# A change to a kernel

A Trainium2 kernel in raw Bass. Each change is traced through the code before it is run; then its result is given, and at the end why.

## The inputs

From the reference program:

~~~python
D_MODEL = 1024
BATCH = 1
SEQ = 256
DEPTH = 2
N_MIXERS = 2
N_ATTN_LAYERS = (DEPTH + 1) // 2
N_GDN_LAYERS = DEPTH // 2
D_FF = 2816
NORM_EPS = 1e-6
ATTN_Q_HEADS = 16
ATTN_KV_HEADS = 4
ATTN_HEAD_DIM = 64
ATTN_GROUP = ATTN_Q_HEADS // ATTN_KV_HEADS
WINDOW = 128
ATTN_BLOCK = 128
ROPE_DIM = ATTN_HEAD_DIM // 4
ROPE_THETA = 500000.0
ATTN_Q_W = ATTN_Q_HEADS * ATTN_HEAD_DIM
ATTN_KV_W = ATTN_KV_HEADS * ATTN_HEAD_DIM
ATTN_IN = ATTN_Q_W + 2 * ATTN_KV_W
GDN_HEADS = 8
GDN_DK = 128
GDN_DV = 128
GDN_CONV = 4
GDN_CHUNK = 64
GDN_QK_W = GDN_HEADS * GDN_DK
GDN_V_W = GDN_HEADS * GDN_DV
GDN_CONV_W = 2 * GDN_QK_W + GDN_V_W
GDN_IN = GDN_CONV_W + GDN_V_W + 2 * GDN_HEADS
kernel_name = "hybrid_swa_sink_gdn_macaron"
_drawn_inputs = setup_inputs
def setup_inputs(seed: int = 0) -> dict:
    key = jax.random.key(seed)
    ks = jax.random.split(key, 24)
    f32 = jnp.float32
    def nrm(k, shape, fan_in):
        return jax.random.normal(k, shape, f32) * (fan_in ** -0.5)
    def gain(k, shape):
        return 1.0 + 0.05 * jax.random.normal(k, shape, f32)
    x = jax.random.normal(ks[0], (BATCH, SEQ, D_MODEL), f32)
    positions = (jnp.arange(SEQ, dtype=jnp.int32)[None, :]
                 + jax.random.randint(ks[1], (BATCH, 1), 0, 4096, dtype=jnp.int32))
    dt = jnp.exp(jax.random.uniform(ks[17], (N_GDN_LAYERS, GDN_HEADS), f32, np.log(1e-3), np.log(1e-1)))
    return {
        "x": x,
        "positions": positions,
        "ffn1_norm": gain(ks[2], (DEPTH, D_MODEL)),
        "ffn1_w_gate_up": nrm(ks[3], (DEPTH, D_MODEL, 2 * D_FF), D_MODEL),
        "ffn1_w_down": nrm(ks[4], (DEPTH, D_FF, D_MODEL), D_FF),
        "mix_norm": gain(ks[5], (DEPTH, D_MODEL)),
        "ffn2_norm": gain(ks[6], (DEPTH, D_MODEL)),
        "ffn2_w_gate_up": nrm(ks[7], (DEPTH, D_MODEL, 2 * D_FF), D_MODEL),
        "ffn2_w_down": nrm(ks[8], (DEPTH, D_FF, D_MODEL), D_FF),
        "attn_w_in": nrm(ks[9], (N_ATTN_LAYERS, D_MODEL, ATTN_IN), D_MODEL),
        "attn_b_in": 0.02 * jax.random.normal(ks[10], (N_ATTN_LAYERS, ATTN_IN), f32),
        "attn_sinks": jax.random.normal(ks[11], (N_ATTN_LAYERS, ATTN_Q_HEADS), f32),
        "attn_w_out": nrm(ks[12], (N_ATTN_LAYERS, ATTN_Q_W, D_MODEL), ATTN_Q_W),
        "attn_b_out": 0.02 * jax.random.normal(ks[13], (N_ATTN_LAYERS, D_MODEL), f32),
        "gdn_w_in": nrm(ks[14], (N_GDN_LAYERS, D_MODEL, GDN_IN), D_MODEL),
        "gdn_conv_w": nrm(ks[15], (N_GDN_LAYERS, GDN_CONV, GDN_CONV_W), GDN_CONV),
        "gdn_A_log": jnp.log(jax.random.uniform(ks[16], (N_GDN_LAYERS, GDN_HEADS), f32, 1.0, 16.0)),
        "gdn_dt_bias": dt + jnp.log(-jnp.expm1(-dt)),
        "gdn_norm_w": gain(ks[18], (N_GDN_LAYERS, GDN_DV)),
        "gdn_w_out": nrm(ks[19], (N_GDN_LAYERS, GDN_V_W, D_MODEL), GDN_V_W),
        "final_norm": gain(ks[20], (D_MODEL,)),
    }
def setup_inputs(seed=0):
    import zlib
    import numpy as np
    out = dict(_drawn_inputs(seed))
    spreads = {}
    factors = {'gdn_norm_w': 2.681}
    for name, (base, spread) in spreads.items():
        noise = np.random.default_rng([zlib.crc32(name.encode()), seed]).standard_normal(out[name].shape)
        drawn = base * np.exp(spread * noise) if base else spread * noise
        out[name] = __import__('jax').numpy.asarray(drawn.astype(out[name].dtype))
    for name, factor in factors.items():
        out[name] = (out[name] * factor).astype(out[name].dtype)
    return out
~~~

## The kernel

This version passes the check below. Parts that the changes do not touch are left out, as marked.

~~~python
from contextlib import ExitStack
import numpy as np
import concourse.bass as bass
from concourse import mybir
ALU = mybir.AluOpType
ACT = mybir.ActivationFunctionType
F32 = mybir.dt.float32
F32R = mybir.dt.float32r
BF16 = mybir.dt.bfloat16
I32 = mybir.dt.int32
AX = mybir.AxisListType.X
P = 128
D = 1024
SEQ = 256
TT = SEQ // P
KT = D // P
# ... lines 17 to 19 left out
EPS = 1e-6
# ... lines 21 to 24 left out
HQ, HKV, DH = 16, 4, 64
# ... lines 26 to 29 left out
GH, DK = 8, 128
HG = 4
NG = GH // HG
CONV = 4
# ... lines 34 to 36 left out
FFN_UNITS = GU_UNITS + DOWN_UNITS
ATT_IN_UNITS, OUT_UNITS = 6, D // (2 * P)
GDN_IN_UNITS = 4 * NG * 2
U_FFN = [0] * 4
U_FFN[0] = 0
U_ATT = U_FFN[0] + FFN_UNITS
U_ATT_OUT = U_ATT + ATT_IN_UNITS
U_FFN[1] = U_ATT_OUT + OUT_UNITS
U_FFN[2] = U_FFN[1] + FFN_UNITS
U_GDN = U_FFN[2] + FFN_UNITS
U_GDN_OUT = U_GDN + GDN_IN_UNITS
# ... lines 48 to 54 stand in the diff
NORM_ROWS, CONV_ROWS = 2 * 3 * KT, CONV * 3 * D // P
def norm_col(e, kt):
    return (e % 3) * 2 * KT + (e // 3) * KT + kt
def quarters(e):
    if e == 6:
# ... lines 60 to 62 left out
RESIDUAL_UNIT = [U_ATT, U_FFN[1], U_FFN[2], U_GDN, U_FFN[3], U_END]
PHASE_UNIT = [U_FFN[0], U_ATT, U_FFN[1], U_FFN[2], U_GDN, U_FFN[3]]
# ... lines 65 to 88 left out
HI_STEP = [i + 6 for i in OUT_LAST]
LO_STEP = [i + 7 for i in OUT_LAST]
BIAS_STEP = 14
PIECE_STEP = {6: 0, 7: 4, 8: 8, 9: 12}
OUT_PARTS = {11: [(0, 1, 0, 0)], 12: [(0, 1, 0, 1)], 13: [(0, 1, 1, 0)], 14: [(0, 1, 1, 1)],
# ... lines 94 to 106 stand in the diff
ROUND = 12582912.0
PI_BELOW = 3.1415925
INV_FREQ = THETA ** (-np.arange(0, 2 * ROT, 2, dtype=np.float32) / (2 * ROT))
def build(nc, x, positions, ffn1_norm, ffn1_w_gate_up, ffn1_w_down, mix_norm, ffn2_norm,
          ffn2_w_gate_up, ffn2_w_down, attn_w_in, attn_b_in, attn_sinks, attn_w_out, attn_b_out,
# ... lines 112 to 114 left out
    with ctx:
        def sb(name, shape, dt=F32, where=ctx):
            return where.enter_context(nc.sbuf_tensor(name, shape, dt))
        def sem(name):
            return ctx.enter_context(nc.semaphore(name))
        sb("to_grid_0", [P, 96])
        x_sb = sb("x_sb", [P, TT, D])
        xT_hi = sb("xT_hi", [P, KT, SEQ], F32R)
        xT_lo = sb("xT_lo", [P, KT, SEQ], F32R)
# ... lines 124 to 126 left out
        y_sb = sb("y_sb", [P, TT, D])
# ... lines 128 to 130 left out
        conv_cols = sb("conv_cols", [P, CONV_ROWS])
# ... lines 132 to 139 left out
        with ExitStack() as ffn_mem:
            hT_hi = sb("hT_hi", [P, DFF // P * SEQ], F32R, ffn_mem)
# ... lines 142 to 175 left out
        with ExitStack() as gdn_mem:
            g_oT_hi = sb("g_oT_hi", [P, KT, SEQ], F32R, gdn_mem)
            g_oT_lo = sb("g_oT_lo", [P, KT, SEQ], F32R, gdn_mem)
            cT = [sb(f"{n}_T", [P, HG, SEQ], F32, gdn_mem) for n in "qkv"]
            v_beta = sb("v_beta", [P, TT, HG, DK], F32, gdn_mem)
# ... lines 181 to 189 left out
            gates = sb("gates", [P, 10, TT, GH], F32, gdn_mem)
            sc = sb("sc", [P, 14, TT, HG], F32, gdn_mem)
# ... lines 192 to 198 left out
            with ExitStack() as late:
                Lm = [sb(f"Lm{t}", [P, HG, P], F32, late) for t in range(TT)]
                A_odd = [[sb(f"A_odd{t}_{b}", [P, HG * P // 2], F32, late) for b in LEVELS] for t in range(TT)]
                Y = [sb(f"Y{t}", [P, HG, P], F32, late) for t in range(TT)]
                X = [sb(f"X{t}", [P, HG, P], F32, late) for t in range(TT)]
                XT = [sb(f"XT{t}", [P, HG, P], F32, late) for t in range(TT)]
            AT = [y_sb[:, t, D // 2:D].rearrange("p (h n) -> p h n", h=HG) for t in range(TT)]
            X_of = [[X[t], Lm[t]] for t in range(TT)]
        bank = [ctx.enter_context(nc.psum_tensor(f"bank{i}", [P, BANK], F32)) for i in range(8)]
# ... lines 208 to 293 left out
        conv_sum = sem("conv_sum")
        conv_ready = sem("conv_ready")
        z_silu = sem("z_silu")
        z_ready = sem("z_ready")
        g_fill = sem("g_fill")
# ... lines 299 to 309 stand in the diff
        cum_ready = sem("cum_ready")
        cum_stored = sem("cum_stored")
        R_loaded = [sem(f"R_loaded{t}") for t in range(TT)]
        decay_masked = sem("decay_masked")
        decay_diff = sem("decay_diff")
        decay_exp = sem("decay_exp")
        KK_psum = sem("KK_psum")
        QK_psum = sem("QK_psum")
        A_ready = sem("A_ready")
# ... lines 319 to 375 left out
        def _(sp):
# ... lines 377 to 414 left out
            def load_R(g):
                if g:
                    sp.wait_ge(g_fill, FILLS_G * (g - 1) + FILL_O + TT)
                else:
                    sp.wait_ge(cum_stored, 16)
                for t in range(TT):
                    r = cum_dram[t * GH + HG * g:t * GH + HG * (g + 1), :].rearrange("(o h) n -> o (h n)", o=1)
                    sp.dma_start(Lm[t][:].rearrange("p h n -> p (h n)"),
                                 r.broadcast_to([P, HG * P])).then_inc(R_loaded[t], 16)
# ... lines 424 to 462 left out
        def _(pool):
            steps = [0]
            def after(ins):
                steps[0] += 1
                ins.then_inc(pool_step, 1)
                pool.wait_ge(pool_step, steps[0])
# ... lines 469 to 493 left out
            for t in range(TT):
                pool.wait_ge(q_biased, TT + t + 1)
                rotate(y_sb[:, t, BANK:D].rearrange("p (h d) -> p h d", d=DH), t, BANK // DH).then_inc(q_rot, 1)
                pool.wait_ge(q_rot, TT + t + 1)
            pool.wait_ge(unit_done, U_GDN)
# ... lines 499 to 522 left out
            for g in range(NG):
# ... lines 524 to 530 left out
                for t in range(TT):
                    pool.wait_ge(decay_exp, TT * g + t + 1)
                    pool.affine_select(Lm[t][:], Lm[t][:], pattern=[[0, HG], [-1, P]], compare_op=ALU.is_ge,
                                       fill=0.0, base=0, channel_multiplier=1).then_inc(decay_masked, 1)
                for t in range(TT):
                    pool.wait_ge(A_ready, TT * g + t + 1)
                    after(pool.tensor_tensor(first_halves(t, 0), even_odd(Y[t][:], 0),
                                             even_odd(level1[:].unsqueeze(1).broadcast_to([P, HG, P]), 0), ALU.mult))
                    pool.tensor_tensor(first_halves(t, 0), first_halves(t, 0),
                                       even_odd(ident[:].unsqueeze(1).broadcast_to([P, HG, P]), 0),
                                       ALU.add).then_inc(X_first, 1)
                for n, b in enumerate(LEVELS):
                    for t in range(TT):
                        pool.wait_ge(g_evac_act, EVACS_G * g + 2 + t + 1)
                        pool.tensor_copy(A_odd[t][n][:].rearrange("p (n b) -> p n b", b=b),
                                         block_columns(AT[t].rearrange("p h n -> p (h n)"), b, 1)).then_inc(A_packed, 1)
                for n, b in enumerate(LEVELS):
                    x, y = n % 2, (n + 1) % 2
                    for t in range(TT):
# ... lines 550 to 553 left out
                        if n == 0:
                            pool.wait_ge(X_odd, TT * g + t + 1)
                            pool.wait_ge(g_fill, FILLS_G * g + FILL_AQK + t + 1)
# ... lines 557 to 570 left out
        def _(act):
# ... lines 572 to 589 left out
            def square(e, t, src, junk):
                act.activation(junk, src, ACT.Square, accum_out=ssq[:, t:t + 1]).then_inc(ssq_ready, 1)
            def root(n, cols=slice(0, TT)):
                act.wait_ge(inv_ready, n)
                act.activation(rstd[:, cols], inv_ms[:, cols], ACT.Sqrt).then_inc(rstd_ready, 1)
            def enter_hi(e, ns=range(4)):
                for n in ns:
                    t, half = quarters(e)[n]
                    act.wait_ge(xT_psum, 4 * e + n + 1)
                    for j in range(4):
                        kt = 4 * half + j
                        z = act.activation(xT_hi[:, kt, t * P:(t + 1) * P], enter_bank(e, n, j), ACT.Copy,
                                           scale=norm_cols[:, norm_col(e, kt):norm_col(e, kt) + 1])
# ... lines 603 to 610 left out
            def gate_chunk(f, j, i, before):
                u, c = U_FFN[f] + 2 * j, NCH * f + j
                act.wait_ge(unit_done, u + 2 + 4 * i)
                for t in range(TT):
                    if c >= 2 or looped(i):
                        act.wait_ge(h_ready, 2 * (c - 2) + t + 1 + 4 * i)
                    act.activation(silu_g[j % 2][:, t, :], bank[gu_banks(j)[t]][:, 0:FC], ACT.Silu,
                                   scale=rstd[:, t:t + 1]).then_inc(silu_ready, 1)
# ... lines 619 to 623 left out
            def ffn(f):
# ... lines 625 to 642 left out
                if f == 0:
                    act.wait_ge(cols_psum, 2)
                    act.activation(conv_cols[:], bank[5][:, 0:CONV_ROWS], ACT.Copy).then_inc(conv_cols_ready, 1)
# ... lines 646 to 670 left out
            for j in range(4):
                act.activation(xT_hi[:, j, 0:P], bank[FIRST_BANKS[j]][:, 0:P], ACT.Copy,
                               scale=norm_cols[:, norm_col(0, j):norm_col(0, j) + 1]).then_inc(
# ... lines 674 to 681 left out
            act.dma_start(b_out[:], attn_b_out[0:1, :].broadcast_to([P, D])).then_inc(a_loaded, 16)
# ... lines 683 to 688 left out
            def att_evac(f, dst, src):
                act.wait_ge(a_fill, f + 1)
                act.activation(dst, src, ACT.Copy).then_inc(a_evac, 1)
# ... lines 692 to 702 left out
            for s in range(STEPS + 3):
# ... lines 704 to 709 left out
                if s < len(ITEMS):
# ... lines 711 to 716 left out
                    for h in range(2):
                        z = act.activation(pr[:, h, 0:keys], bank[6 + s % 2][:, h * keys:(h + 1) * keys], ACT.Exp,
                                           scale=DH ** -0.5, bias=sm_nmax[:, s, h:h + 1],
                                           accum_out=sm_sum[:, s, h:h + 1])
                    z.then_inc(exp_done, 1)
                for n in range(len(OUTS)):
                    if s == SINK_STEP[n]:
                        act.wait_ge(off_ready, n + 1)
                        act.activation(sm_sink[:, 4 * n:4 * n + 4, :], sm_off[:, 4 * n:4 * n + 4, :],
                                       ACT.Exp).then_inc(sink_done, 1)
# ... lines 727 to 744 left out
            act.wait_ge(unit_done, U_GDN)
            act.dma_start(wba[:], gdn_w_in[0].rearrange("(t p) n -> p t n", p=P)[:, :, 4 * D:4 * D + 2 * GH]
# ... lines 747 to 749 left out
            act.dma_start(norm_w[:], gdn_norm_w[0:1, :].broadcast_to([P, DK])).then_inc(g_loaded, 16)
            split_hi(U_GDN + RING - 1)
# ... lines 752 to 757 left out
            act.activation(wba_hi[:, :, 0:2 * GH], wba[:], ACT.Copy).then_inc(wba_hi_ready, 1)
            def conv_products(g, part):
                n = 4 * g + part
                if g and part == 0:
                    split_hi(U_GDN + 2 * n + 4)
# ... lines 763 to 770 stand in the diff
                    if not g or part:
                        split_hi(U_GDN + 2 * n + 4)
# ... lines 773 to 784 stand in the diff
                act.wait_ge(g_fill, FILLS_G * g + f + 1)
                act.activation(dst, bank[4 + f % 2][:].rearrange("p (h n) -> p h n", h=HG),
                               ACT.Copy).then_inc(g_evac_act, 1)
            def copy(ready, value, dst, b, signal):
                act.wait_ge(ready, value)
                act.activation(dst, bank[b][:].rearrange("p (h n) -> p h n", h=HG), ACT.Copy).then_inc(signal, 1)
            for g in range(NG):
                def b_and_a():
                    act.wait_ge(ba_psum, 1)
                    act.activation(ba_T[:], bank[6][:, 0:SEQ], ACT.Copy).then_inc(ba_ready, 1)
                def k_scaled():
                    act.wait_ge(k_scales, g + 1)
                    for h in range(HG):
                        z = act.activation(k_dec[:, h, :], bank[4][:, h * DK:(h + 1) * DK], ACT.Copy,
                                           scale=gates[:, 4, 0, HG * g + h:HG * g + h + 1])
                    z.then_inc(g_evac_k, 1)
                    for h in range(HG):
# ... lines 802 to 809 stand in the diff
                conv_silu(g, 0)
                if g == 0:
                    act.wait_ge(gate_dve, GATE_6)
                    act.activation(gates[:, 7], gates[:, 0], ACT.Exp, scale=-1.0).then_inc(gate_act, 1)
                    act.activation(gates[:, 8], gates[:, 6], ACT.Exp).then_inc(gate_act, 1)
                    act.activation(head_vec[:, 2, :], head_vec[:, 0, :], ACT.Exp).then_inc(gate_act, 1)
                    act.wait_ge(gate_act, 3)
                    act.activation(gates[:, 9], gates[:, 8], ACT.Ln, bias=1.0).then_inc(gate_act, 1)
                    act.wait_ge(cum_psum, 1)
                    act.activation(cum_T[:], bank[3][0:TT * GH, 0:P], ACT.Copy).then_inc(cum_ready, 1)
                    act.wait_ge(cum_ready, 1)
# ... lines 821 to 840 stand in the diff
                act.wait_ge(unit_done, U_GDN + 8 * (g + 1))
                for t in range(TT):
                    if g:
                        act.wait_ge(O_final, TT * g)
                    act.activation(y_sb[:, t, 0:HG * DK].rearrange("p (h n) -> p h n", h=HG), bank[t][:].rearrange("p (h n) -> p h n", h=HG),
                                   ACT.Silu, scale=rstd[:, t:t + 1]).then_inc(z_silu, 1)
                for t in range(TT):
                    act.wait_ge(g_fill, FILLS_G * g + FILL_XO + t + 1)
                    act.activation(XT[t][:, 0:2, :], bank[4 + t][:, 0:2 * P].rearrange("p (h n) -> p h n", h=2),
                                   ACT.Copy).then_inc(g_evac_act, 1)
                conv_silu(g, 2)
                for t in range(TT):
                    g_copy(g, FILL_AQK + t, AqkT[t][:])
                nl = len(LEVELS)
                for n in range(1, nl):
# ... lines 856 to 859 left out
                    if n <= TT:
                        t = n - 1
                        act.wait_ge(g_fill, FILLS_G * g + FILL_V + t + 1)
                        for h in range(HG):
                            z = act.activation(v_beta[:, t, h, :], bank[4 + t][:, h * DK:(h + 1) * DK], ACT.Copy,
                                               scale=sc[:, 4, t, h:h + 1])
                        z.then_inc(g_evac_act, 1)
                for t in range(TT):
                    g_copy(g, FILL_X + t, XT[t][:])
                copy(U_psum, TT * g + 1, Y[0][:], U_BANK[0], U_ready)
# ... lines 870 to 875 stand in the diff
                    for h in range(HG):
                        z = act.activation(AT[t][:, h, :], Lm[t][:, h, :], ACT.Square, accum_out=sc[:, 8, t, h:h + 1])
                    z.then_inc(O_ssq, 1)
                act.wait_ge(o_inv, g + 1)
                act.activation(sc[:, 7], sc[:, 11], ACT.Sqrt).then_inc(o_root, 1)
                split_hi(U_GDN + 8 * g + 10)
                for t in range(TT):
                    act.wait_ge(g_fill, FILLS_G * g + FILL_O + t + 1)
# ... lines 884 to 886 left out
                split_hi(U_GDN + 8 * g + 11)
# ... lines 888 to 890 left out
            act.activation(spare[:], norm_cols[:, 0:1], ACT.Sqrt)
            def final_square(t, half):
                act.wait_ge(resid_ready, 4 * 5 + 2 * t + half + 1)
                act.activation(silu_g[half][:].rearrange("p t n -> p (t n)"), x_sb[:, t, half * BANK:(half + 1) * BANK], ACT.Square,
                               accum_out=ssq_half[:, t, half:half + 1]).then_inc(ssq_ready, 1)
            def final_scale(t, half):
# ... lines 897 to 899 left out
                act.activation(y_sb[:, t, at], y_sb[:, t, at], ACT.Copy,
                               scale=rstd[:, t:t + 1]).then_inc(y_ready[t][half], 1)
# ... lines 902 to 912 left out
        def _(dve):
            steps = [0]
            def after(ins):
                steps[0] += 1
                ins.then_inc(vec_step, 1)
                dve.wait_ge(vec_step, steps[0])
            def split_lo(u0, i=0):
                dve.wait_ge(hi_ready, u0 + 1 + 4 * i)
                dve.tensor_tensor(w_lo[u0 % RING][:], w_raw[u0 % RING][:], w_hi[u0 % RING][:].bitcast(F32),
                                  ALU.subtract).then_inc(split_ready, 1)
            def parts_lo(u0):
                for j in range(4):
# ... lines 925 to 929 left out
                    dve.tensor_tensor(w_lo[u0][:, at], w_raw[u0][:, at], w_hi[u0][:, at].bitcast(F32),
                                      ALU.subtract).then_inc(part_split if j < 3 else split_ready, 1)
# ... lines 932 to 942 left out
            def residual(e, n, factor):
# ... lines 944 to 949 left out
                dve.scalar_tensor_tensor(x_sb[:, t, half * BANK:(half + 1) * BANK], bank[acc[t][half]][:],
                                         factor, x_sb[:, t, half * BANK:(half + 1) * BANK],
                                         ALU.mult, ALU.add).then_inc(resid_ready, 1)
# ... lines 953 to 968 left out
            def inverse_rms(count, cols=slice(0, TT)):
                dve.wait_ge(ssq_ready, count)
                after(dve.tensor_scalar(mean_sq[:, cols], ssq[:, cols], 1.0 / D, EPS, ALU.mult, ALU.add))
                dve.reciprocal(inv_ms[:, cols], mean_sq[:, cols]).then_inc(inv_ready, 1)
            def hT_lo_part(f, j, i):
                dve.wait_ge(hT_hi_ready, NCH * f + j + 1 + 2 * i)
                at = bass.ds((j + 2 * i) * BANK, BANK)
                dve.tensor_tensor(hT_lo[:, at], bank[4 + j % 2][:], hT_hi[:, at].bitcast(F32),
                                  ALU.subtract).then_inc(hT_lo_ready, 1)
# ... lines 978 to 1056 left out
            for j in range(4):
# ... lines 1058 to 1070 left out
                dve.tensor_tensor(w_lo[0][:, at], w_raw[0][:, at], w_hi[0][:, at].bitcast(F32),
                                  ALU.subtract).then_inc(first_split if j < 3 else split_ready, 1)
# ... lines 1073 to 1104 left out
            def q_bias(c, tiles=range(TT)):
# ... lines 1106 to 1109 left out
                for t in tiles:
                    dve.scalar_tensor_tensor(y_sb[:, t, c * BANK:(c + 1) * BANK], bank[ATT_BANKS[1 + c][t]][:], rstd[:, t:t + 1],
                                             b_in[:, c * BANK:(c + 1) * BANK], ALU.mult,
                                             ALU.add).then_inc(q_biased, 1)
# ... lines 1114 to 1118 left out
            for s in range(STEPS + 4):
# ... lines 1120 to 1127 left out
                for n, (c, t) in enumerate(OUTS):
                    four = slice(4 * n, 4 * n + 4)
                    if s == OFF_STEP[n]:
                        dve.wait_ge(max_ready, s + 1)
                        dve.tensor_tensor(sm_off[:, four, :], sm_nmax[:, four, :],
                                          sink[:, 8 * c:8 * c + 8].rearrange("p (i h) -> p i h", h=2),
                                          ALU.add).then_inc(off_ready, 1)
# ... lines 1135 to 1146 left out
                if BIAS_STEP <= s < BIAS_STEP + 4:
# ... lines 1148 to 1151 left out
                    dve.tensor_tensor(x_sb[:, t, at], x_sb[:, t, at], b_out[:, at], ALU.add).then_inc(bias_added, 1)
# ... lines 1153 to 1157 left out
                for n, (c, t) in enumerate(OUTS):
                    if s == LO_STEP[n]:
                        dve.wait_ge(o_hi_ready, n + 1)
                        dst = slice(t * P, (t + 1) * P)
                        dve.tensor_tensor(a_oT_lo[:, 4 * c:4 * c + 4, dst],
                                          bank[2 * c + t][:].rearrange("p (k n) -> p k n", k=4),
                                          a_oT_hi[:, 4 * c:4 * c + 4, dst].bitcast(F32),
                                          ALU.subtract).then_inc(o_lo_ready, 1)
            for d in range(OUT_UNITS - 2):
                split_lo(U_ATT_OUT + d + RING)
# ... lines 1168 to 1172 left out
            split_lo(U_GDN + RING - 1)
            dve.wait_ge(wba_hi_ready, 1)
            dve.tensor_tensor(wba_lo[:, :, 0:2 * GH], wba[:], wba_hi[:, :, 0:2 * GH].bitcast(F32),
                              ALU.subtract).then_inc(wba_ready, 1)
            def conv_scale(g, part):
                dve.wait_ge(rows_ready, 1)
                dve.wait_ge(unit_done, U_GDN + 2 * (4 * g + part) + 2)
                for b in range(2):
                    u = bank[CONV_BANKS[g][part][b]][:].rearrange("p (h n) -> p h n", h=2)
                    dve.tensor_tensor(u, u, rstd_rows[:].rearrange("p t n -> p (t n)").unsqueeze(1).broadcast_to(
# ... lines 1183 to 1197 stand in the diff
                            after(z)
                if part < 2 and split:
                    split_lo(U_GDN + 2 * n + 4)
                    if n:
                        split_lo(U_GDN + 2 * n + 5)
            def split_lo_part(u0, j):
                at = slice(j * BANK, (j + 1) * BANK)
                dve.wait_ge(hi_ready, u0 + 1)
                dve.tensor_tensor(w_lo[u0 % RING][:, at], w_raw[u0 % RING][:, at], w_hi[u0 % RING][:, at].bitcast(F32),
                                  ALU.subtract).then_inc(g_piece_lo if j < 3 else split_ready, 1)
# ... lines 1208 to 1211 left out
            def o_lo(g):
                for t in range(TT):
                    dve.wait_ge(o_hi_ready, 4 + TT * g + t + 1)
                    dst = slice(t * P, (t + 1) * P)
                    dve.tensor_tensor(g_oT_lo[:, HG * g:HG * (g + 1), dst],
                                      bank[4 + t][:].rearrange("p (h n) -> p h n", h=HG),
                                      g_oT_hi[:, HG * g:HG * (g + 1), dst].bitcast(F32),
                                      ALU.subtract).then_inc(o_lo_ready, 1)
            gsteps = [0]
            for g in range(NG):
                hs = slice(HG * g, HG * (g + 1))
                if g:
# ... lines 1224 to 1232 stand in the diff
                    ba = bank[7][:, 0:TT * P].rearrange("p (t c) -> p t c", t=TT)
                    for t in range(TT):
                        gate(dve.scalar_tensor_tensor(gates[:, 5, t], ba[:, t, GH:2 * GH], rstd[:, t:t + 1],
                                                      head_vec[:, 1, :], ALU.mult, ALU.add))
                    for t in range(TT):
                        last = gate(dve.tensor_scalar(gates[:, 0, t], ba[:, t, 0:GH], rstd[:, t:t + 1], None, ALU.mult))
                    dve.wait_ge(gate_dve, last)
                    assert gate(dve.scalar_tensor_tensor(
                        gates[:, 6], gates[:, 5], -1.0, gates[:, 5], ALU.mult, ALU.min)) == GATE_6
                    dve.wait_ge(gate_act, 4)
                    dve.wait_ge(gate_dve, gate(dve.tensor_scalar(gates[:, 7], gates[:, 7], 1.0, None, ALU.add)))
                    gate(dve.reciprocal(gates[:, 0], gates[:, 7]))
                    dve.wait_ge(gate_dve, gate(dve.scalar_tensor_tensor(
                        gates[:, 6], gates[:, 5], 0.0, gates[:, 9], ALU.max, ALU.add)))
                    assert gate(dve.scalar_tensor_tensor(
                        gates[:, 1], gates[:, 6], -1.0, head_vec[:, 2, :].unsqueeze(1).broadcast_to([P, TT, GH]),
                        ALU.mult, ALU.mult)) == GATE_G
                    split_lo(U_GDN + 5)
                    dve.wait_ge(dec_psum, 2)
                    sums = bank[2][:, 0:2 * TT * GH].rearrange("p (s t h) -> p s t h", s=2, t=TT)
                    dve.wait_ge(gate_dve, gate(dve.tensor_copy(gates[:, 2], sums[:, 0])))
# ... lines 1254 to 1294 stand in the diff
                                      Lm[t][:].rearrange("p h n -> p (h n)"), ALU.mult).then_inc(Aqk_ready, 1)
                nl = len(LEVELS)
                for n, b in enumerate(LEVELS):
                    for t in range(TT):
                        dve.wait_ge(Y_psum, TT * (nl * g + n) + t + 1)
                        dve.tensor_tensor(Y[t][:, 0:2, :],
# ... lines 1301 to 1303 left out
                    if n < 4:
                        split_lo_part(U_GDN + 8 * g + 8, n)
                    x, y = n % 2, (n + 1) % 2
                    for t in range(TT):
                        dve.wait_ge(Z_psum, TT * (nl * g + n) + t + 1)
                        dve.tensor_tensor(next_halves(X_of[t][y], b, 0), by_next(half_of(X_of[t][x], 0), b),
                                          by_next(bank[Z_BANK[t]][:, 0:2 * P], b), ALU.subtract).then_inc(X_ready, 1)
                split_lo(U_GDN + 8 * g + 9)
                dve.wait_ge(O_psum, TT * g + 1)
                dve.tensor_copy(Lm[0][:].rearrange("p h n -> p (h n)"), bank[O_BANK[0]][:]).then_inc(O_ready, 1)
                dve.wait_ge(QS_psum, g + 1)
                for h in range(HG):
                    z = dve.tensor_scalar(Lm[1][:, h, :], bank[QS_BANK][:, h * P:(h + 1) * P],
                                          gates[:, 3, 1, HG * g + h:HG * g + h + 1], None, ALU.mult)
                z.then_inc(QS_ready, 1)
                dve.wait_ge(QS_ready, g + 1)
                dve.wait_ge(O_psum, TT * g + 2)
# ... lines 1321 to 1326 stand in the diff
                after(dve.tensor_scalar(sc[:, 10], sc[:, 10], EPS, None, ALU.add))
                dve.reciprocal(sc[:, 11], sc[:, 10]).then_inc(o_inv, 1)
                dve.wait_ge(o_root, g + 1)
                after(dve.tensor_tensor(sc[:, 10], sc[:, 7], sc[:, RHO], ALU.mult))
                for t in range(TT):
                    dve.wait_ge(z_ready, TT * g + t + 1)
                    for h in range(HG):
                        z = dve.scalar_tensor_tensor(Lm[t][:, h, :], Lm[t][:, h, :], sc[:, 10, t, h:h + 1],
                                                     y_sb[:, t, h * DK:(h + 1) * DK], ALU.mult, ALU.mult)
                    z.then_inc(O_final, 1)
                for n in range(10, 12):
                    split_lo(U_GDN + 8 * g + n)
            o_lo(NG - 1)
            for d in range(OUT_UNITS - 2):
                split_lo(U_GDN_OUT + d + RING)
# ... lines 1342 to 1348 left out
            def final_first_mean(t):
                dve.wait_ge(ssq_ready, TT * 6 + 2 * t + 1)
                after(dve.tensor_scalar(mean_half[:, t:t + 1], ssq_half[:, t, 0:1], 1.0 / D, EPS, ALU.mult, ALU.add))
            def final_mean(t):
                dve.wait_ge(ssq_ready, TT * 6 + 2 * t + 2)
                after(dve.scalar_tensor_tensor(mean_sq[:, t:t + 1], ssq_half[:, t, 1:2], 1.0 / D,
                                               mean_half[:, t:t + 1], ALU.mult, ALU.add))
                dve.reciprocal(inv_ms[:, t:t + 1], mean_sq[:, t:t + 1]).then_inc(inv_ready, 1)
# ... lines 1357 to 1373 left out
        def _(pe):
# ... lines 1375 to 1535 left out
            for s in range(STEPS):
# ... lines 1537 to 1577 left out
                for part in OUT_PARTS.get(s, []):
                    out_part(*part)
# ... lines 1580 to 1584 left out
                    o_transposes_att(len(OUTS) - 1)
            for d in range(2, OUT_UNITS):
                out_unit(U_ATT_OUT, d, OUT_UNITS, att_o,
                         lambda kt, t: pe.wait_ge(o_lo_ready, 2 * (kt // HALF_PAIRS) + t + 1), E_FFN[1], ATT_ACC)
            ffn(1, E_FFN[2])
# ... lines 1590 to 1602 stand in the diff
                    z = pe.transpose(bank[4 + t][:, h * P:(h + 1) * P], source(t, h), ident[:])
                z.then_inc(g_fill, 1)
            def channel_unit(u0, kh, banks, e=None, part=range(4 * HG)):
                wait_split(pe, u0)
                if e is not None:
                    pe.wait_ge(xT_lo_ready, 4 * e + quarters(e).index((TT - 1, kh)) + 1)
                for m in part:
                    h, j = m // 4, m % 4
                    kt = 4 * kh + j
                    z = products(bank[banks[h // 2]][:, (h % 2) * SEQ:(h % 2 + 1) * SEQ],
                                 ring(u0, slice(j * BANK + h * P, j * BANK + (h + 1) * P)),
                                 (xT_hi[:, kt, :], xT_lo[:, kt, :]),
                                 start=(kt == 0 and h % 2 == 0), stop=(kt == KT - 1),
                                 skip_group_check=True)
                    if m == 4 * HG - 1:
                        z.then_inc(unit_done, 1)
# ... lines 1619 to 1624 left out
            def entered_channel_unit(u0, kh, banks):
                wait_split(pe, u0)
                for j in range(4):
# ... lines 1628 to 1634 left out
                    for h in range(HG):
                        z = products(bank[banks[h // 2]][:, (h % 2) * SEQ:(h % 2 + 1) * SEQ],
# ... lines 1637 to 1657 left out
            def heads(b, a, m, ready=None):
                for h in range(HG):
                    z = pe.matmul(bank[b][:, h * P:(h + 1) * P], a(h), m(h), start=True, stop=True)
                return z
# ... lines 1662 to 1671 left out
            q_T, k_T, v_T = cT
            nl = len(LEVELS)
            for g in range(NG):
                u = U_GDN + 8 * g
                tile = [slice(t * P, (t + 1) * P) for t in range(TT)]
                if g == 0:
                    entered_channel_unit(u, 0, CONV_BANKS[g][0])
                    entered_channel_unit(u + 1, 1, CONV_BANKS[g][0])
                else:
                    wait_split(pe, u)
                    by_quarters(u, CONV_BANKS[g][0], range(EARLY_Q, 4 * HG))
                    channel_unit(u + 1, 1, CONV_BANKS[g][0], None, range(LATE_O))
                    pe.wait_ge(O_ready, TT * g)
                    o_transposes(g - 1)
                    channel_unit(u + 1, 1, CONV_BANKS[g][0], None, range(LATE_O, 4 * HG))
                if g == 0:
                    pe.wait_ge(wba_ready, 1)
                    for kt in range(KT):
                        z = products(bank[6][:, 0:SEQ], (wba_hi[:, kt, :], wba_lo[:, kt, :]),
                                     (xT_hi[:, kt, :], xT_lo[:, kt, :]), start=(kt == 0), stop=(kt == KT - 1))
                    z.then_inc(ba_psum, 1)
                channel_unit(u + 2, 0, CONV_BANKS[g][1])
# ... lines 1694 to 1698 left out
                channel_unit(u + 3, 1, CONV_BANKS[g][1])
                if g == 0:
                    pe.wait_ge(gate_dve, GATE_G)
                    pe.wait_ge(g_masks, 1)
                    pe.wait_ge(conv_ready, 1)
                    n = TT * GH
                    pe.matmul(bank[2][:, 0:n], upper[:], gates[:, 1].rearrange("p t h -> p (t h)"),
                              start=True, stop=True)
                    pe.matmul(bank[2][:, n:2 * n], ones[:], gates[:, 1].rearrange("p t h -> p (t h)"),
# ... lines 1708 to 1727 stand in the diff
                    g_transposes(g, FILL_A + t, lambda t, h: Y[t][:, h, :])
                for t in range(TT):
                    heads(QK_BANK[t], lambda h: q_T[:, h, tile[t]],
                          lambda h: k_T[:, h, tile[t]]).then_inc(QK_psum, 1)
                in_unit(u + 7, 0, 1, (0, 1))
                for t in range(TT):
                    pe.wait_ge(X_first, TT * g + t + 1)
                    pe.wait_ge(X_odd, TT * g + t + 1)
                    g_transposes(g, FILL_XO + t, lambda t, p: pair(half_of(X[t], 1), p))
                for n, b in enumerate(LEVELS):
# ... lines 1738 to 1756 left out
                    if n == 0:
                        for t in range(TT):
                            g_transposes(g, FILL_AQK + t, lambda t, h: Lm[t][:, h, :])
                    elif n <= TT:
                        pe.wait_ge(conv_ready, 3 * g + 3)
# ... lines 1762 to 1764 left out
                    for t in range(TT):
                        if n == 0:
                            pe.wait_ge(g_evac_act, EVACS_G * g + 4 + t + 1)
# ... lines 1768 to 1770 left out
                        pairs(Z_BANK[t], lambda p: XT[t][:, p, :], lambda p: Y[t][:, p, :]).then_inc(Z_psum, 1)
# ... lines 1772 to 1777 left out
                pe.wait_ge(g_evac_act, EVACS_G * (g + 1) - 1)
                heads(U_BANK[0], lambda h: XT[0][:, h, :], lambda h: v_beta[:, 0, h, :]).then_inc(U_psum, 1)
                pe.wait_ge(g_evac_act, EVACS_G * (g + 1))
                heads(W_BANK, lambda h: k_w[:, h, :], lambda h: XT[1][:, h, :]).then_inc(W_psum, 1)
                pe.wait_ge(U_ready, TT * g + 1)
                heads(S_BANK, lambda h: k_dec[:, h, :], lambda h: Y[0][:, h, :]).then_inc(S_psum, 1)
                heads(O_BANK[0], lambda h: AqkT[0][:, h, :], lambda h: Y[0][:, h, :]).then_inc(O_psum, 1)
# ... lines 1785 to 1791 left out
                heads(QS_BANK, lambda h: q_T[:, h, tile[1]], lambda h: X[0][:, h, :]).then_inc(QS_psum, 1)
                pe.wait_ge(U_ready, TT * g + 2)
                heads(O_BANK[1], lambda h: AqkT[1][:, h, :], lambda h: Y[1][:, h, :]).then_inc(O_psum, 1)
# ... lines 1795 to 1797 left out
            pe.wait_ge(O_ready, TT * NG - 1)
# ... lines 1799 to 1822 left out
~~~

## The check

Each version is built for the chip and then run in the instruction-level simulator with its race detector on. The run must end, and the outputs must be finite and agree with the reference within bounds. A version can fail by a data race, a semaphore race, a deadlock, NaN or inf, wrong values, a read of memory that it has not written, or a refusal by the build. The simulator fills memory that was never written with NaN and refuses most reads of bytes that still belong to an earlier tile.

## Change 1, to the kernel above

~~~diff
--- before.py
+++ after.py
@@ -48,7 +48,8 @@
 U_FFN[3] = U_GDN_OUT + OUT_UNITS
 U_END = U_FFN[3] + FFN_UNITS
 E_FFN, E_ATT, E_GDN = [0, 2, 3, 5], 1, 4
-GDN_COLS = [part * D + g * HG * DK for g in range(NG) for part in range(4)]
+GDN_PARTS = [1, 0, 2, 3]
+GDN_COLS = [part * D + g * HG * DK for g in range(NG) for part in GDN_PARTS]
 ATT_COLS = [D, 0, BANK]
 A_LOADS, G_LOADS = 3, 4
 GATE_6, GATE_G, GATE_SUMS = 5, 9, 11
@@ -94,13 +95,13 @@
              15: [(1, 1, 0, 0)], 16: [(1, 1, 0, 1)], 17: [(1, 1, 1, 0), (0, 0, 0, 0), (0, 0, 0, 1)],
              18: [(1, 1, 1, 1), (0, 0, 1, 0), (0, 0, 1, 1)]}
 CONV_BANKS = [[(2, 3), (0, 1), (6, 7)], [(0, 1), (2, 3), (6, 7)]]
-KK_BANK, QK_BANK = [2, 3], [2, 3]
+KK_BANK, QK_BANK = [[2, 3], [0, 1]], [2, 3]
 Y_BANK, Z_BANK, XT_BANK = [2, 3], [2, 3], [6, 7]
 EARLY_Q, LATE_O = 2 * (len(LEVELS) - 1), 11
 U_BANK, O_BANK, W_BANK, S_BANK, QS_BANK = [2, 6], [7, 3], 3, 6, 2
 RHO, RK = 12, 13
 R_BEFORE = [10, 15]
-FILL_Q, FILL_K, FILL_A, FILL_XO, FILL_AQK, FILL_V, FILL_X, FILL_O, FILLS_G = range(0, 18, 2)
+FILL_K, FILL_Q, FILL_A, FILL_XO, FILL_AQK, FILL_V, FILL_X, FILL_O, FILLS_G = range(0, 18, 2)
 EVACS_G = 12
 TWO_PI = 2 * np.pi
 TURN = [6.28125, 0.001935302734375, TWO_PI - 6.28125 - 0.001935302734375]
@@ -299,11 +300,13 @@
         g_evac_act = sem("g_evac_act")
         g_evac_k = sem("g_evac_k")
         k_scales = sem("k_scales")
-        kq_inv = sem("kq_inv")
-        kq_root = sem("kq_root")
+        k_inv = sem("k_inv")
+        q_inv = sem("q_inv")
+        k_root = sem("k_root")
+        q_root = sem("q_root")
         o_inv = sem("o_inv")
         o_root = sem("o_root")
-        kq_ssq = sem("kq_ssq")
+        k_ssq = sem("k_ssq")
         X_odd = sem("X_odd")
         g_piece_lo = sem("g_piece_lo")
         cum_psum = sem("cum_psum")
@@ -763,8 +766,8 @@
                 for b in range(2):
                     act.wait_ge(conv_scaled, 2 * (3 * g + part) + b + 1)
                     for h in (2 * b, 2 * b + 1):
-                        col = (CONV - 1) * 24 + part * 8 + HG * g + h
-                        z = act.activation(cT[part][:, h, :], bank[CONV_BANKS[g][part][b]][:, (h % 2) * SEQ:(h % 2 + 1) * SEQ],
+                        col = (CONV - 1) * 24 + GDN_PARTS[part] * 8 + HG * g + h
+                        z = act.activation(cT[GDN_PARTS[part]][:, h, :], bank[CONV_BANKS[g][part][b]][:, (h % 2) * SEQ:(h % 2 + 1) * SEQ],
                                            ACT.Copy, scale=conv_cols[:, col:col + 1])
                     z.then_inc(conv_first, 1)
                 if part < 2:
@@ -773,12 +776,13 @@
                     split_hi(U_GDN + 2 * n + 5)
             def conv_silu(g, part):
                 act.wait_ge(conv_sum, HG * (3 * g + part + 1))
-                act.activation(cT[part][:], cT[part][:], ACT.Silu).then_inc(conv_ready, 1)
+                channels = cT[GDN_PARTS[part]]
+                act.activation(channels[:], channels[:], ACT.Silu).then_inc(conv_ready, 1)
             def squares(g, f, row, signal):
                 t = f % 2
                 act.wait_ge(g_fill, FILLS_G * g + f + 1)
                 for h in range(HG):
-                    z = act.activation(Y[t][:, h, :], bank[4 + f % 2][:, h * DK:(h + 1) * DK], ACT.Square,
+                    z = act.activation(AT[t][:, h, :], bank[4 + f % 2][:, h * DK:(h + 1) * DK], ACT.Square,
                                        accum_out=sc[:, row, t, h:h + 1])
                 z.then_inc(signal, 1)
             def g_copy(g, f, dst):
@@ -802,8 +806,6 @@
                         z = act.activation(k_w[:, h, :], bank[5][:, h * DK:(h + 1) * DK], ACT.Copy,
                                            scale=sc[:, 6, 1, h:h + 1])
                     z.then_inc(g_evac_k, 1)
-                    for t in range(TT):
-                        g_copy(g, FILL_A + t, AT[t])
                 conv_products(g, 0)
                 if g == 0:
                     b_and_a()
@@ -821,20 +823,27 @@
                     act.dma_start(cum_dram, cum_T[:]).then_inc(cum_stored, 16)
                 conv_products(g, 1)
                 conv_silu(g, 1)
-                for t in range(TT):
-                    squares(g, t, 0, g_evac_act)
+                def decays():
+                    for t in range(TT):
+                        act.wait_ge(decay_diff, TT * g + t + 1)
+                        act.activation(Lm[t][:], Lm[t][:], ACT.Exp, scale=-1.0).then_inc(decay_exp, 1)
                 if g == 0:
                     act.wait_ge(gate_dve, GATE_SUMS)
                     act.activation(gates[:, 3], gates[:, 2], ACT.Exp).then_inc(gate_act, 1)
                     act.activation(gates[:, 4], gates[:, 5], ACT.Exp).then_inc(gate_act, 1)
-                for t in range(TT):
-                    act.wait_ge(decay_diff, TT * g + t + 1)
-                    act.activation(Lm[t][:], Lm[t][:], ACT.Exp, scale=-1.0).then_inc(decay_exp, 1)
+                else:
+                    decays()
                 act.activation(spare[:], norm_cols[:, 0:1], ACT.Sqrt)
-                act.wait_ge(kq_inv, g + 1)
-                act.activation(sc[:, RHO:RK + 1], sc[:, 2:4], ACT.Sqrt).then_inc(kq_root, 1)
+                act.wait_ge(k_inv, g + 1)
+                act.activation(sc[:, RK], sc[:, 3], ACT.Sqrt).then_inc(k_root, 1)
+                k_scaled()
+                if g == 0:
+                    decays()
+                for t in range(TT):
+                    squares(g, FILL_Q + t, 0, g_evac_act)
                 conv_products(g, 2)
-                k_scaled()
+                for t in range(TT):
+                    g_copy(g, FILL_A + t, AT[t])
                 for n in range(8, 10):
                     split_hi(U_GDN + 8 * g + n)
                 act.activation(spare[:], norm_cols[:, 0:1], ACT.Silu)
@@ -870,6 +879,8 @@
                 copy(W_psum, g + 1, X[1][:], W_BANK, W_ready)
                 copy(S_psum, g + 1, X[0][:], S_BANK, S_ready)
                 act.activation(spare[:], norm_cols[:, 0:1], ACT.Sqrt)
+                act.wait_ge(q_inv, g + 1)
+                act.activation(sc[:, RHO], sc[:, 2], ACT.Sqrt).then_inc(q_root, 1)
                 copy(U_psum, TT * g + 2, Y[1][:], U_BANK[1], U_ready)
                 for t in range(TT):
                     act.wait_ge(O_ready, TT * g + t + 1)
@@ -1183,15 +1194,16 @@
                         [P, 2, SEQ]), ALU.mult).then_inc(conv_scaled, 1)
             def conv(g, part, split=True):
                 n = 4 * g + part
+                channels = cT[GDN_PARTS[part]]
                 for shift in range(1, CONV):
                     for h in range(HG):
                         if shift == 1 and h % 2 == 0:
                             dve.wait_ge(conv_first, 2 * (3 * g + part) + h // 2 + 1)
-                        col = (CONV - 1 - shift) * 24 + part * 8 + HG * g + h
+                        col = (CONV - 1 - shift) * 24 + GDN_PARTS[part] * 8 + HG * g + h
                         src = bank[CONV_BANKS[g][part][h // 2]]
                         z = dve.scalar_tensor_tensor(
-                            cT[part][:, h, shift:SEQ], src[:, (h % 2) * SEQ:(h % 2 + 1) * SEQ - shift],
-                            conv_cols[:, col:col + 1], cT[part][:, h, shift:SEQ], ALU.mult, ALU.add)
+                            channels[:, h, shift:SEQ], src[:, (h % 2) * SEQ:(h % 2 + 1) * SEQ - shift],
+                            conv_cols[:, col:col + 1], channels[:, h, shift:SEQ], ALU.mult, ALU.add)
                         if shift == CONV - 1:
                             z.then_inc(conv_sum, 1)
                         elif h == HG - 1:
@@ -1224,9 +1236,18 @@
                     split_lo(U_GDN + 8 * g + 4)
                 conv_scale(g, 0)
                 conv(g, 0, not g)
+                def decay_differences():
+                    for t in range(TT):
+                        dve.wait_ge(R_loaded[t], 16 * (g + 1))
+                        for h in range(HG):
+                            z = dve.tensor_scalar(Lm[t][:, h, :], Lm[t][:, h, :],
+                                                  gates[:, 2, t, HG * g + h:HG * g + h + 1], 0.0,
+                                                  ALU.subtract, ALU.max)
+                        z.then_inc(decay_diff, 1)
                 if g:
                     o_lo(g - 1)
                     split_lo(U_GDN + 8 * g + 5)
+                    decay_differences()
                 if g == 0:
                     dve.wait_ge(dec_psum, 1)
                     dve.wait_ge(g_loaded, 16 * G_LOADS)
@@ -1254,41 +1275,39 @@
                     assert gate(dve.tensor_tensor(gates[:, 5], sums[:, 1], gates[:, 2], ALU.subtract)) == GATE_SUMS
                 conv_scale(g, 1)
                 conv(g, 1, False)
-                split_lo(U_GDN + 8 * g + 6)
-                for t in range(TT):
-                    dve.wait_ge(R_loaded[t], 16 * (g + 1))
-                    for h in range(HG):
-                        z = dve.tensor_scalar(Lm[t][:, h, :], Lm[t][:, h, :],
-                                              gates[:, 2, t, HG * g + h:HG * g + h + 1], 0.0,
-                                              ALU.subtract, ALU.max)
-                    z.then_inc(decay_diff, 1)
-                split_lo(U_GDN + 8 * g + 7)
-                conv_scale(g, 2)
                 for t in range(TT):
                     dve.wait_ge(KK_psum, TT * g + t + 1)
                     for h in range(HG):
-                        z = dve.scalar_tensor_tensor(v_beta[:, t, h, :], bank[KK_BANK[t]][:, h * P:(h + 1) * P], 1.0,
+                        z = dve.scalar_tensor_tensor(v_beta[:, t, h, :], bank[KK_BANK[g][t]][:, h * P:(h + 1) * P], 1.0,
                                                      ident[:], ALU.mult, ALU.mult, accum_out=sc[:, 1, t, h:h + 1])
-                    z.then_inc(kq_ssq, 1)
-                dve.wait_ge(g_evac_act, EVACS_G * g + 2)
-                dve.wait_ge(kq_ssq, TT * (g + 1))
-                dve.tensor_scalar(sc[:, 2], sc[:, 0], float(DK), float(DK) * EPS, ALU.mult, ALU.add)
+                    z.then_inc(k_ssq, 1)
+                dve.wait_ge(k_ssq, TT * (g + 1))
                 after(dve.tensor_scalar(sc[:, 3], sc[:, 1], EPS, None, ALU.add))
-                dve.reciprocal(sc[:, 2:4], sc[:, 2:4]).then_inc(kq_inv, 1)
-                dve.wait_ge(kq_root, g + 1)
+                dve.reciprocal(sc[:, 3], sc[:, 3]).then_inc(k_inv, 1)
+                dve.wait_ge(k_root, g + 1)
                 dve.wait_ge(gate_act, 6)
                 after(dve.tensor_tensor(sc[:, 4], sc[:, RK], gates[:, 0, :, hs], ALU.mult))
                 after(dve.tensor_tensor(sc[:, 5], sc[:, 4], sc[:, RK], ALU.mult))
                 dve.scalar_tensor_tensor(sc[:, 6], sc[:, 5], -1.0, gates[:, 3, :, hs],
                                          ALU.mult, ALU.mult).then_inc(k_scales, 1)
+                if g == 0:
+                    split_lo(U_GDN + 8 * g + 6)
+                    decay_differences()
                 for t in range(TT):
                     dve.wait_ge(decay_masked, TT * g + t + 1)
                     dve.wait_ge(KK_psum, TT * g + t + 1)
                     for h in range(HG):
-                        z = dve.scalar_tensor_tensor(Y[t][:, h, :], bank[KK_BANK[t]][:, h * P:(h + 1) * P],
+                        z = dve.scalar_tensor_tensor(Y[t][:, h, :], bank[KK_BANK[g][t]][:, h * P:(h + 1) * P],
                                                      sc[:, 5, t, h:h + 1], Lm[t][:, h, :], ALU.mult, ALU.mult)
                     z.then_inc(A_ready, 1)
+                if g:
+                    split_lo(U_GDN + 8 * g + 6)
+                split_lo(U_GDN + 8 * g + 7)
+                conv_scale(g, 2)
                 conv(g, 2)
+                dve.wait_ge(g_evac_act, EVACS_G * g + 2)
+                after(dve.tensor_scalar(sc[:, 2], sc[:, 0], float(DK), float(DK) * EPS, ALU.mult, ALU.add))
+                dve.reciprocal(sc[:, 2], sc[:, 2]).then_inc(q_inv, 1)
                 for t in range(TT):
                     dve.wait_ge(QK_psum, TT * g + t + 1)
                     dve.tensor_tensor(Lm[t][:].rearrange("p h n -> p (h n)"), bank[QK_BANK[t]][:],
@@ -1321,6 +1340,7 @@
                 dve.tensor_tensor(Lm[1][:].rearrange("p h n -> p (h n)"),
                                   Lm[1][:].rearrange("p h n -> p (h n)"), bank[O_BANK[1]][:],
                                   ALU.add).then_inc(O_ready, 1)
+                dve.wait_ge(q_root, g + 1)
                 after(dve.tensor_tensor(sc[:, 9], sc[:, RHO], sc[:, RHO], ALU.mult))
                 dve.wait_ge(O_ssq, TT * (g + 1))
                 after(dve.scalar_tensor_tensor(sc[:, 10], sc[:, 8], 1.0 / DK, sc[:, 9], ALU.mult, ALU.mult))
@@ -1590,13 +1610,13 @@
             ffn(2, E_GDN)
             def g_transposes(g, f, source):
                 t = f % 2
-                if f < 2:
+                if f < FILL_Q:
                     if g:
                         pe.wait_ge(o_lo_ready, 4 + TT * (g - 1) + t + 1)
                 elif f < FILL_A:
+                    pe.wait_ge(g_evac_k, TT * g + t + 1)
+                elif f < FILL_XO:
                     pe.wait_ge(g_evac_act, EVACS_G * g + t + 1)
-                elif f < FILL_XO:
-                    pe.wait_ge(g_evac_k, TT * g + t + 1)
                 else:
                     pe.wait_ge(g_evac_act, EVACS_G * g + 2 + (f - FILL_XO) + 1)
                 for h in range(2 if f // TT == FILL_XO // TT else HG):
@@ -1708,20 +1728,22 @@
                               start=True, stop=True).then_inc(dec_psum, 1)
                     pe.matmul(bank[3][0:n, 0:P], gates[:, 1].rearrange("p t h -> p (t h)"), upper[:],
                               start=True, stop=True).then_inc(cum_psum, 1)
+                pe.wait_ge(conv_ready, 3 * g + 1)
+                for t in range(TT):
+                    g_transposes(g, FILL_K + t, lambda t, h: k_T[:, h, tile[t]])
                 channel_unit(u + 4, 0, CONV_BANKS[g][2])
-                pe.wait_ge(conv_ready, 3 * g + 1)
-                for t in range(TT):
-                    g_transposes(g, FILL_Q + t, lambda t, h: q_T[:, h, tile[t]])
-                channel_unit(u + 5, 1, CONV_BANKS[g][2])
-                pe.wait_ge(conv_ready, 3 * g + 2)
-                for t in range(TT):
-                    g_transposes(g, FILL_K + t, lambda t, h: k_T[:, h, tile[t]])
                 if g == 0:
                     pe.wait_ge(gate_dve, GATE_G + 2)
                     pe.wait_ge(cum_ready, 1)
                 for t in range(TT):
-                    heads(KK_BANK[t], lambda h: k_T[:, h, tile[t]],
+                    heads(KK_BANK[g][t], lambda h: k_T[:, h, tile[t]],
                           lambda h: k_T[:, h, tile[t]]).then_inc(KK_psum, 1)
+                channel_unit(u + 5, 1, CONV_BANKS[g][2])
+                pe.wait_ge(conv_ready, 3 * g + 2)
+                for t in range(TT):
+                    g_transposes(g, FILL_Q + t, lambda t, h: q_T[:, h, tile[t]])
+                if g:
+                    pe.wait_ge(A_ready, TT * (g + 1))
                 in_unit(u + 6, 0, 0, (0, 1))
                 for t in range(TT):
                     pe.wait_ge(A_ready, TT * g + t + 1)
~~~

### Trace

1. Hunks in order.
   - `GDN_PARTS=[1,0,2,3]` reorders `GDN_COLS`.
   - `KK_BANK` becomes per group, [2,3] then [0,1]. `FILL_K`=0 and `FILL_Q`=2.
   - The `kq_*` semaphores split into `k_inv/q_inv/k_root/q_root/k_ssq`.
   - ACT: `conv_products` and `conv_silu` index through `GDN_PARTS`. The `squares` junk moves from `Y` to `AT`. The A copies leave `k_scaled`. The order of `decays`, the roots and `k_scaled` changes. The rho root moves late.
   - DVE: `conv` is indexed. `decay_differences` moves (early for g=1, after `k_scales` for g=0). The K path precedes A, then come splits 6 and 7, `conv_scale(g,2)` and the q inverse. `q_root` is awaited before row 9.
   - PE: the guards of `g_transposes` change. The order becomes K transposes, u+4, KK, u+5, Q transposes, and for g=1 an `A_ready` wait before `in_unit(u+6)`.

2. Does part 0 carry K everywhere? The columns for g=0 become [1024,0,2048,3072] and for g=1 [1536,512,2560,3584]. The first part writes `cT[1]`=k_T with tap columns `(CONV-1)*24+8+4g+h`; the shifted taps use the same mapping. PE waits `conv_ready` 3g+1 and transposes k_T, then 3g+2 for q_T. V stays part 2 and its wait 3g+3 is unchanged. The line that turns `GDN_COLS` into loads is left out, but Z keeps index 3. The mapping is consistent.

3. Fills on banks 4/5: f=0,1 is K, 2,3 is Q, 4,5 is A.
   - K for g=1 waits `o_lo_ready` 5 and 6, after the DVE reads of banks 4 and 5.
   - Q waits `g_evac_k` 2g+1 and 2g+2. `k_scaled` increments once after reading bank 4 and once after bank 5.
   - A waits `g_evac_act` 12g+1 and 12g+2, raised by `squares(g, FILL_Q+t)`, which waits `g_fill` 16g+3 and 16g+4.
   - The A copies then raise `g_evac_act` to 12g+3 and 12g+4, the values that Pool and XO await. Twelve per group is preserved.

4. KK for g=0 in banks 2,3. These held K's conv source, and `conv_ready`≥1 follows all conv sums. Bank 2 then holds the sums DVE reads: `GATE_G+2`=11=`GATE_SUMS` covers both reads. Bank 3 is read for `cum_T`, closed by `cum_ready`. QK goes to 2,3 after both `A_ready` waits of the A loop, so DVE has left KK.

5. KK for g=1 in banks 0,1. K's conv used 0,1, closed by `conv_ready`≥4. Q's conv is in 2,3, so DVE may still read those banks while PE writes 0,1. `in_unit(u+6,...,(0,1))` would destroy KK while DVE reads it for A; `pe.wait_ge(A_ready, 4)` stands just before. For g=0 the same unit overwrites Q's conv banks 0,1, closed by `conv_ready`≥2 before the Q transposes. QK on 2,3 for g=1 follows `conv_ready`≥5.

6. Banks 6,7 at u+4: for g=0 they held b/a data. `GATE_G`=9 comes after the two reads of bank 7, and `ba_T` was read before that. Moving u+4 later only adds order.

7. `AT` as junk. For g=1 the last writer is ACT's own O squares, followed by `wait_ge(o_inv,...)`, which DVE raises after `O_ssq`. Pool's packing of AT precedes O. Within a group the A copy writes AT after `g_fill` 5/6, which PE raises after `g_evac_act`, so the two ACT writes have a semaphore chain. For g=0 the last writer is ACT's own `square(E_GDN, ...)`, followed by the `inv_ready` wait in `root(RSTD_GDN)`, which DVE raises after `ssq_ready`. The g=0 first write is sound.

8. `Y` is now first written by DVE at A. For g=1 the former readers are PE's S and O products. DVE waited `O_psum` for both tiles in g=0, so those completed. `v_beta` takes the diagonal earlier, but after `KK_psum`, hence after the group-0 U product; the later ACT write follows the V fill.

9. Scalars. Row 1 accumulates, `k_ssq` 2(g+1) is awaited, row 3 is written with `after`, inverted in place, and `k_inv` leads ACT to write RK. DVE waits `k_root` and `gate_act` 6. Rows 4 and 5 use `after`; row 6 raises `k_scales`. Row 2 waits `g_evac_act` 12g+2, uses `after`, and `q_inv` leads to RHO. The removed shared wait covered RHO; the new `q_root` wait precedes its first reader, row 9. The Trainium skill's VectorE page warns that a same-engine read-after-write needs a semaphore; each such pair here has one.

10. Deadlock, g=0. DVE waits KK; PE needs only split 4, K's silu, gate 11 and `cum_ready`. ACT passes gate exps, then `k_inv`; DVE meets `k_root`, raises `k_scales`, splits unit 6 and awaits R, loaded after `cum_stored`. ACT's `k_scaled` needs K fills and `k_scales` only. `decays` feeds Pool, Pool feeds A. PE needs split 5 (done in the gate block) and `g_evac_k`, then split 6. ACT then waits `conv_scaled` 5, raised after A from `unit_done` 6. A fills need nothing ACT has yet to do. It drains.

11. Deadlock, g=1. DVE awaits `R_loaded` 32 before `conv_scale(1,1)`. SP's load waits `g_fill` 16, from `o_transposes(0)` inside u+1, needing `O_ready`, `O_final` and evacuated banks; `o_lo(0)` already awaits ACT copies of those fills. Could SP be stuck earlier in its queue? Only a load queued before R that needs split 14 would close a cycle; SP's order is left out and shows no such cycle. ACT's `decays` is met early. PE's `A_ready` 4 wait: DVE reaches A with KK, RK and masks, none needing u+6; Pool's few omitted lines cannot be judged.

12. Middle check of splits 6 and 7. Their old slots belong to units u+2 and u+3, both done before KK. ACT's `split_hi` for them stays in `conv_products(g,1)`, ahead of DVE's waits. `conv_scale(g,2)` waits `unit_done` u+6, reached with u+5. Closed.

13. Lm. For g=1 the R load follows the O transposes; DVE subtracts after `R_loaded`, ACT exponentiates after `decay_diff` 2g+t+1, Pool masks, DVE reads. The order is intact on both placements.

14. No fault found. The riskiest new access is group 1's KK in banks 0,1, closed by `pe.wait_ge(A_ready, TT * (g + 1))`. Residual doubt lies in SP's unseen order around `load_R(1)` and in omitted Pool lines. The forecast is a pass.

Verdict before the run: it passes the check (chance of passing: 84 in 100).

### Result

The version passed the check. It also gave the right result on a Trainium2 chip.

## Why change 1 passed

A near version failed with a data race:

~~~text
RaceCondition: Single-core race (core 0)
WRITE(Y0) without proper synchronization with prior op WRITE(Y0) which is Activation instruction #442, but this WRITE is only synchronized with Activation instructions through #440.
Prior Instruction I-1656 : ACT Activation wait:S[g_fill]>=3 out=[dt.float32@Y0_set:[[512, 128], [1, 128]], dt.float32@sc_set:[[112, 128], [1, 1]]] in=[dt.float32@bank4_set:[[512, 128], [1, 128]], 0, 1, 0] func=ActivationFunctionType.Square 
[cut]
~~~

From that version to this one:

~~~diff
--- before.py
+++ after.py
@@ -783,5 +783,5 @@
                 act.wait_ge(g_fill, FILLS_G * g + f + 1)
                 for h in range(HG):
-                    z = act.activation(Y[t][:, h, :], bank[4 + f % 2][:, h * DK:(h + 1) * DK], ACT.Square,
+                    z = act.activation(AT[t][:, h, :], bank[4 + f % 2][:, h * DK:(h + 1) * DK], ACT.Square,
                                        accum_out=sc[:, row, t, h:h + 1])
                 z.then_inc(signal, 1)
~~~

The weak place is the overlap of Q's squares with A. In the kernel before the change, DVE met `dve.wait_ge(g_evac_act, EVACS_G * g + 2)` before writing `Y[t]`, so junk in `Y` was safe. The change moves that wait after `conv(g, 2)`.

Now A waits for `decay_masked` and `KK_psum`, after `k_scales`. For g=0 the latest ACT work in this chain is `decays()`, which precedes the squares; `k_root` comes earlier still. Nothing makes DVE wait for them.

The near version wrote `Y[t]` there. Its message names an ACT `Square` on `Y0` and bank4 with `g_fill` at least 3: `FILL_Q`=2, g=0, t=0. The later writer is cut; likely it is DVE's A write to `Y[0]`. It was ordered with ACT only through #440, while the square is #442.

`z = act.activation(AT[t][:, h, :], ...` removes the shared bytes. `AT` is next written by `g_copy(g, FILL_A + t, AT[t])`. Its fill follows the square: PE waits for `g_evac_act` 12g+t+1 and then raises `g_fill`. For g=1, DVE raises `o_inv` after `O_ssq`, so the older squares into `AT` are finished too.

The deciding rule, from the message and code, is that two engines' writes to the same bytes need a semaphore path.

The trace in hindsight. The forecast was right. Steps 7 and 8 decide it together: the `AT` chain, and `Y` "now first written by DVE at A". Neither states that Q's squares and A now run unordered, and step 14 ranks the KK banks as the riskiest place instead.

Step 6 is false in "the two reads of bank 7": two loops over TT=2 make four reads, counts 1 to 4, all before `GATE_G`=9, so its conclusion stands. Step 1 is false for g=0 in placing "splits 6 and 7" after A: `split_lo(U_GDN + 8 * g + 6)` stands before A when g is 0, as step 10 says, and only split 7 follows it.

Steps 11 and 14 left SP's order and Pool's lines open; the simulator run ended and the chip run was right, so neither deadlocked there. Step 7's reads of `AT` and step 12's slot reuse rest partly on left-out lines.

To carry over. When a wait moves later on an engine, list every buffer it protected, including throwaway outputs of an `accum_out` instruction, and check that each write between the new and old place of the wait still has a semaphore path.
